# A change to a kernel

A Trainium2 kernel in Tile. Each change is traced through the code before it is run; then its result is given, and at the end why.

## The inputs

From the reference program:

~~~python
D_MODEL = 1024
BATCH = 1
SEQ = 512
DEPTH = 1
CHUNK = 64
GMLP_GROUPS = 8
GMLP_GROUP_DIM = 64
GMLP_WIDTH = GMLP_GROUPS * GMLP_GROUP_DIM
GMLP_BLOCK = 128
DIFF_HEADS = 8
DIFF_QK_DIM = 64
DIFF_V_DIM = 2 * DIFF_QK_DIM
DIFF_QK_WIDTH = DIFF_HEADS * 2 * DIFF_QK_DIM
DIFF_WIDTH = DIFF_HEADS * DIFF_V_DIM
Q_BLOCK = 128
N_GROUPS = 4
EXPERTS_PER_GROUP = 8
N_EXPERTS = N_GROUPS * EXPERTS_PER_GROUP
EXPERT_TOPK = 2
EXPERT_HIDDEN = 512
DISPATCH_BLOCK = 256
ALPHA = (2.0 * DEPTH) ** 0.25
BETA = (8.0 * DEPTH) ** -0.25
LN_EPS = 1e-5
RMS_EPS = 1e-5
OFF_U = 0
OFF_V = OFF_U + GMLP_WIDTH
OFF_Q = OFF_V + GMLP_WIDTH
OFF_K = OFF_Q + DIFF_QK_WIDTH
OFF_VAL = OFF_K + DIFF_QK_WIDTH
OFF_GA = OFF_VAL + DIFF_WIDTH
OFF_GB = OFF_GA + D_MODEL
IN_WIDTH = OFF_GB + D_MODEL
kernel_name = 'hybrid_gmlp_diffattn_hmoe_deepnorm'
~~~

The reference program's inputs, by name, type and shape:

~~~text
x: float32 [1, 512, 1024]
w_in: float32 [1, 1024, 6144]
b_in: float32 [1, 6144]
sg_ln_g: float32 [1, 512]
sg_ln_b: float32 [1, 512]
sg_w: float32 [1, 8, 128, 128]
sg_b: float32 [1, 8, 128]
w_branch_a: float32 [1, 512, 1024]
lam_q1: float32 [1, 64]
lam_k1: float32 [1, 64]
lam_q2: float32 [1, 64]
lam_k2: float32 [1, 64]
subln_g: float32 [1, 128]
w_branch_b: float32 [1, 1024, 1024]
w_out: float32 [1, 1024, 1024]
ln1_g: float32 [1, 1024]
ln1_b: float32 [1, 1024]
w_group: float32 [1, 1024, 4]
b_group: float32 [1, 4]
w_expert: float32 [1, 1024, 32]
b_expert: float32 [1, 32]
w_gate: float32 [1, 32, 1024, 512]
w_up: float32 [1, 32, 1024, 512]
w_down: float32 [1, 32, 512, 1024]
ln2_g: float32 [1, 1024]
ln2_b: float32 [1, 1024]
~~~

## The kernel

This version passes the check below. Parts that the changes do not touch are left out, as marked.

~~~python
import math
from contextlib import ExitStack
import concourse.bass as bass
import concourse.tile as tile
from concourse import mybir
from concourse.bass import ds
from concourse._compat import with_exitstack
F32 = mybir.dt.float32
F32R = mybir.dt.float32r
BF = mybir.dt.bfloat16
F16 = mybir.dt.float16
I32 = mybir.dt.int32
U32 = mybir.dt.uint32
AF = mybir.ActivationFunctionType
OP = mybir.AluOpType
AX = mybir.AxisListType.X
PS = bass.MemoryType.PSUM
T = 512
D = 1024
NT = 4
HEADS = 8
E = 32
FF = 512
CAP = 64
ALPHA = 2.0 ** 0.25
# ... lines 26 to 32 left out
def dram(ap, offset, dims):
    return bass.AP(tensor=ap.tensor, offset=ap.offset + offset, ap=dims)
@with_exitstack
def hybrid_block(ctx: ExitStack, tc: tile.TileContext, x, w_in, b_in, sg_ln_g, sg_ln_b, sg_w, sg_b,
                 w_branch_a, lam_q1, lam_k1, lam_q2, lam_k2, subln_g, w_branch_b, w_out,
                 ln1_g, ln1_b, w_group, b_group, w_expert, b_expert, w_gate, w_up, w_down,
# ... lines 39 to 41 left out
    V, S, G, P = nc.vector, nc.scalar, nc.gpsimd, nc.tensor
# ... lines 43 to 51 left out
    G.affine_select(out=ident, in_=ident, pattern=[[-1, 128]], compare_op=OP.not_equal, fill=1.0,
                    base=0, channel_multiplier=1)
    eps_c = const.tile([128, 1], F32, name="eps_c")
    G.memset(eps_c, EPS)
    def bcast(pool, src, off, n, name, **kw):
        t = pool.tile([128, n], F32, name=name, **kw)
        G.dma_start(t, dram(src, off, [[0, 128], [1, n]]))
# ... lines 59 to 65 left out
    def slot(tag, dtype=F32, shape=(128, 4, 512)):
# ... lines 67 to 86 left out
    def split(src, hi, lo):
        S.copy(hi, src)
        V.tensor_sub(lo, src, hi.bitcast(F32))
# ... lines 90 to 92 left out
    def wload(parts):
        raw = big.tile([128, 2, 512], F32, name="wraw", tag="raw", bufs=2)
        c = 0
        for src, row0, ld, col0, n in parts:
            nc.sync.dma_start(raw[:, :, c:c + n], dram(src, row0 * ld + col0, [[ld, 128], [128 * ld, 2], [1, n]]))
            c += n
        return raw
    def wsplit(raw, nsplit=3):
        w = slot(f"W{wcount[0] % nsplit}", F32R, [128, 2] + list(raw.shape[1:]))
        wcount[0] += 1
        split(raw, w[:, 0], w[:, 1])
# ... lines 104 to 108 left out
    for i in range(2):
        big.tile([128, 2, 512], F32, name="wraw", tag="raw", bufs=2)
# ... lines 111 to 115 left out
    def load_x(d):
        t = O[d // 4][:, d % 4].rearrange("p (t c) -> p t c", t=NT)
        nc.sync.dma_start(t, dram(x, d * 128, [[D, 128], [128 * D, NT], [1, 128]]))
# ... lines 119 to 135 left out
    G.iota(dist, pattern=[[-1, 512]], base=384, channel_multiplier=1, allow_small_or_imprecise_dtypes=True)
# ... lines 137 to 143 left out
    G.dma_start(brow[0:48, :], dram(b_in, 0, [[128, 48], [1, 128]]))
# ... lines 145 to 147 left out
    def bias_columns():
# ... lines 149 to 151 left out
        V.tensor_scalar(sub8, bcol[:, 48:49], 1.0 - LAM_INIT, None, op0=OP.mult)
# ... lines 153 to 155 left out
    for i, src in enumerate((lam_q1, lam_k1, lam_q2, lam_k2)):
        G.dma_start(lq[:, i, :], dram(src, 0, [[0, 128], [1, 64]]))
    def lambda_value():
        lscr, lsum, lexp = lbuf[:, 256:320], lbuf[:, 320:322], lbuf[:, 322:324]
        for i in range(2):
            V.scalar_tensor_tensor(lscr, lq[:, 2 * i], 1.0, lq[:, 2 * i + 1], op0=OP.mult, op1=OP.mult,
                                   accum_out=lsum[:, i:i + 1])
        S.activation(lexp, lsum, AF.Exp)
        V.tensor_scalar(lam, lexp[:, 0:1], lexp[:, 1:2], LAM_INIT, op0=OP.subtract, op1=OP.add)
# ... lines 165 to 172 left out
    def unit_load(i):
# ... lines 174 to 176 left out
        if isinstance(parts, int):
            u, k4 = divmod(parts, 8)
            uraw[i] = big.tile([128, 4, 256], F32, name="wraw", tag="raw", bufs=2)
            nc.sync.dma_start(uraw[i], dram(w_in, k4 * 512 * 6144 + OFF_VAL + u * 256,
# ... lines 181 to 204 left out
    def start_qk(acc, xs):
# ... lines 206 to 218 left out
        cs = [slice(c * 128, (c + 1) * 128) for c in range(4)]
        for kk in range(2):
            for c in range(4):
                for i in range(2):
                    P.matmul(acc[c], lhsT=hi[:, kk, cs[c]], rhs=xT[kk][i], start=kk == 0 and i == 0, stop=False)
# ... lines 224 to 230 left out
            for c in range(4):
                P.matmul(acc[c], lhsT=lo[:, kk, cs[c]], rhs=xT[kk][0], start=False, stop=False)
            step()
    def project_qk(u):
        acc = [bank("acc") for _ in range(4)]
        xs = {}
        for k2 in range(4):
# ... lines 238 to 249 left out
            for c in range(4):
                for kk in range(2):
                    k = 2 * k2 + kk
                    cs = slice(c * 128, (c + 1) * 128)
                    mm3(acc[c], hi[:, kk, cs], lo[:, kk, cs], xT[k][0], xT[k][1], k == 0, k == 7)
# ... lines 255 to 260 left out
    def take_qk(u, c, ps):
# ... lines 262 to 270 left out
        V.scalar_tensor_tensor(lo, ps, b, hi.bitcast(F32), op0=OP.add, op1=OP.subtract)
# ... lines 272 to 277 left out
        for dst, src in moves:
            nc.sync.dma_start(dst.bitcast(F32), src.bitcast(F32))
    def project_v(u):
# ... lines 281 to 283 left out
        raw = [bank("acc") for _ in range(2)]
        for k4 in range(2):
            hi, lo = unit(6 * u + 4 + k4)
            for t in range(NT):
                ts = slice(t * 128, (t + 1) * 128)
                o = raw[t // 2][:, (t % 2) * 256:(t % 2) * 256 + 256]
# ... lines 290 to 295 left out
                if k4 == 1 and t % 2:
                    t2 = t // 2
                    vf = qp.tile([128, 2, 256], F32, name="vf", bufs=1)
                    V.tensor_tensor(vf, raw[t2].rearrange("p (t c) -> p t c", t=2),
                                    bv[:, None, :].to_broadcast([128, 2, 256]), op=OP.add)
# ... lines 301 to 304 left out
    def head_bias(h):
        if h < HEADS:
            biases[h] = ap.tile([128, 512], F32, name="bias", tag="bias")
            G.tensor_scalar(biases[h], dist, -8.0 * 2.0 ** -(h + 1), None, op0=OP.mult)
    o32 = []
    def head_steps(base, h, QS, K1, kl, vh, vl, at_once=False):
# ... lines 311 to 313 left out
        def scores(qt):
# ... lines 315 to 323 left out
            for c in range(2):
                j = qt * 2 + c
                V.tensor_tensor_reduce(ee[qt][c], sp[c][:, :nk], biases[h][:, 512 - nk:], -0.125, 3e38, op0=OP.add,
# ... lines 327 to 332 left out
        def weights(qt):
            j, ra = slice(qt * 2, qt * 2 + 2), small["ra"]
            V.reciprocal(ra[:, j], small["sm"][:, j])
            V.tensor_scalar(ra[:, qt * 2 + 1:qt * 2 + 2], ra[:, qt * 2 + 1:qt * 2 + 2], lam, -1.0, op0=OP.mult, op1=OP.mult)
# ... lines 337 to 339 left out
        def differ(qt):
            ra = small["ra"]
            V.scalar_tensor_tensor(ee[qt][0], ee[qt][0], ra[:, qt * 2:qt * 2 + 1], ee[qt][1], op0=OP.mult, op1=OP.add)
        def transposed(g):
# ... lines 344 to 348 left out
            for i, (qt, kt) in enumerate(blocks):
# ... lines 350 to 354 left out
        def values():
# ... lines 356 to 358 left out
            for kt, g, c0, n in plan:
                for i, (l, r) in enumerate(((vh, 0), (vh, 1), (vl, 0))):
# ... lines 361 to 378 left out
        for i, qt in enumerate((3, 2, 1, 0)):
            plan += [(i + n, f(g, qt)) for n, g in ((4, differ), (3, scale), (2, weights), (1, exps))]
        for i, g in enumerate((2, 1, 0)):
# ... lines 382 to 395 left out
    def sublayer_norm(o32, pm):
# ... lines 397 to 404 left out
        V.scalar_tensor_tensor(hsel, hw[:, 0], 0.0, hw[:, 1], op0=OP.is_equal, op1=OP.add)
# ... lines 406 to 414 left out
        V.scalar_tensor_tensor(rms, rinv[:, 0], low[:, 1:2], rinv[:, 1], op0=OP.mult, op1=OP.add)
        on = []
        for h in range(HEADS):
            pb = bank("w")
            P.matmul(pb, lhsT=hsel[:, h], rhs=rms, start=True, stop=True)
            on.append(gp.tile([128, T], F32, name="on", bufs=2))
            V.scalar_tensor_tensor(on[h], o32[h], sub8, pb, op0=OP.mult, op1=OP.mult)
# ... lines 422 to 438 left out
    def project_uv(part, dst, manual):
# ... lines 440 to 451 left out
        for t in range(NT):
            V.tensor_tensor(dst[:, t], acc[t], buv, op=OP.add)
# ... lines 454 to 497 left out
    def norm_stats(pool, src, nchunk, name):
        st = pool.tile([128, nchunk, 6], F32, name=name + "st", bufs=2)
        for i in range(nchunk):
            V.bn_stats(st[:, i], src[:, i * 512:(i + 1) * 512])
        return norm_finish(pool, st, name)
    def norm_finish(pool, st, name):
        mv = pool.tile([128, 2], F32, name=name + "mv", bufs=2)
        V.bn_aggr(mv, st)
        rstd = pool.tile([128, 1], F32, name=name + "rstd", bufs=2)
        S.activation(rstd, mv[:, 1:2], AF.Sqrt, bias=eps_c)
        V.reciprocal(rstd, rstd)
        return mv[:, 0:1], rstd
    for t in range(NT):
        mean, rstd = norm_stats(gp, vv[:, t], 1, "sg")
        V.scalar_tensor_tensor(vv[:, t], vv[:, t], mean, sgg, op0=OP.subtract, op1=OP.mult)
        V.scalar_tensor_tensor(vv[:, t], vv[:, t], rstd, sgb, op0=OP.mult, op1=OP.add)
        split(vv[:, t], vvh[:, t], vvl[:, t])
    for g in range(8):
        pm = bank("w")
        gs = slice(g * 64, (g + 1) * 64)
        po = pm[:, :256].rearrange("p (n c) -> p n c", n=4)
        mm3(po, wsT[g // 4][0][:, g % 4], wsT[g // 4][1][:, g % 4], vvh[:, :, gs], vvl[:, :, gs], True, True)
        V.scalar_tensor_tensor(vv[:, :, gs], po, bs[:, g:g + 1], uu[:, :, gs], op0=OP.add, op1=OP.mult)
    for f in range(4):
        pt = bank("w")
        for t in range(NT):
            P.transpose(pt[:, t * 128:(t + 1) * 128], vv[:, t, f * 128:(f + 1) * 128], ident)
        split(pt, *zT[f])
    if "zT" in dbg:
        for f in range(4):
            nc.sync.dma_start(dbg["zT"][f], zT[f][0].bitcast(F32))
            nc.sync.dma_start(dbg["zTl"][f], zT[f][1].bitcast(F32))
    gm.close()
    g1.close()
    late2 = mkpool(ctx, "late2", "right")
    hp = mkpool(ctx, "hp", "left")
    h = [hp.tile([128, D], F32, name=f"h{t}") for t in range(NT)]
    sTp = mkpool(ctx, "sTp", "left")
    S_ = [slot(f"S{i}", F32R) for i in range(4)]
    sT = [(S_[f // 2][:, 2 * (f % 2)], S_[f // 2][:, 2 * (f % 2) + 1]) for f in range(8)]
    slot("E1")
    slot("E2")
    mv = mkpool(ctx, "mv", "left")
    p4 = ExitStack()
    rp0 = mkpool(p4, "rp0", "left")
    rq = mkpool(p4, "rq", "left")
    rz = mkpool(p4, "rz", "left")
    p3 = ExitStack()
    rp1 = mkpool(p3, "rp1", "left")
    def big4(i, name, shape=(128, 2, T)):
        return (rp1 if i else rp0).tile(list(shape), F32, name=name, tag=f"t{i}")
    big4(0, "part")
    LA = rq.tile([128, NT, 40], F32, name="LA")
    M8 = rq.tile([128, NT, 2, 8], F32, name="M8")
    wb = rq.tile([128, NT, E], F32, name="wb")
    gx = rq.tile([128, NT, 8], F32, name="gx")
    gw = rq.tile([128, 3, NT], F32, name="gw")
    G.memset(LA, -BIG)
    ring = ["E0", "E1", "E2", "O0", "O1", "O2", "O3", "Z0", "Z1", "X0", "X1", "X2", "X3", "S0", "S1"]
    chunks, loaded = {}, set()
    def ring_at(i):
        return ring[(i - 2) % len(ring)]
    NP = E // 2
    order = [(p, c) for p in range(NP - 2) for c in range(12)]
    for cs in ((0, 8), (8, 10), (10, 12)):
        order += [(p, c) for p in (NP - 2, NP - 1) for c in range(*cs)]
    where = {pc: i for i, pc in enumerate(order)}
    def chunk_load(dst, i, kk):
        p, c = order[i]
        if c < 8:
            src = dram((w_gate, w_up)[c // 4], (2 * p * D + 256 * (c % 4) + 128 * kk) * FF,
                       [[FF, 128], [D * FF, 2], [1, FF]])
        elif p < NP - 1 or c < 10:
            src = dram(w_down, (2 * p * FF + 256 * (c % 2) + 128 * kk) * D + 512 * ((c - 8) // 2),
                       [[D, 128], [FF * D, 2], [1, 512]])
        else:
            for j in range(2):
                nc.sync.dma_start(dst[:, j].rearrange("p (k c) -> p k c", k=4),
                                  dram(w_down, (2 * p + j) * FF * D + 512 + 256 * (c - 10) + 128 * kk,
                                       [[D, 128], [128 * D, 4], [1, 128]]))
            return
        nc.sync.dma_start(dst, src)
    held = {}
    def halves(tag):
        if tag not in held:
            if tag == "raw":
                held[tag] = [big.tile([128, 2, 512], F32, name="craw", tag="raw", bufs=2) for _ in range(2)]
            elif tag == "F1":
                held[tag] = [slot(tag, F32, (128, 2, 512))]
            else:
                c = slot(tag, F32, (128, 2, 2, 512))
                held[tag] = [c[:, kk] for kk in range(2)]
        return held[tag]
    def load_half(i, kk):
        if (i, kk) not in loaded:
            loaded.add((i, kk))
            if i not in chunks:
                chunks[i] = [None, None]
            if i == 1:
                chunks[i][kk] = halves(("F1", "raw")[kk])[kk]
            else:
                chunks[i][kk] = halves(ring_at(i) if i else "F0")[kk]
            chunk_load(chunks[i][kk], i, kk)
    def load_chunks(i0, i1):
        for i in range(i0, min(i1, 12 * (E // 2))):
            for kk in range(2):
                load_half(i, kk)
    def chunk(p, r, j, k):
        return chunks[where[p, r + k // 2]][k % 2][:, j]
    front = [(w_in, k2 * 256, 6144, OFF_GB, 512) for k2 in range(3, 4)]
    for n in range(2):
        if n:
            front += [(w_in, k2 * 256, 6144, OFF_GB + 512, 512) for k2 in range(4)]
        front += [(w_branch_b, k2 * 256, 1024, n * 512, 512) for k2 in range(4)]
        front += [(w_branch_a, k2 * 256, 1024, n * 512, 512) for k2 in range(2)]
        front += [(w_in, k2 * 256, 6144, OFF_GA + n * 512, 512) for k2 in range(4)]
    w_out0 = len(front)
    front += [(w_out, (v % 4) * 256, 1024, (v // 4) * 512, 512) for v in range(8)]
    raws, units = {}, {}
    def front_load(i):
        if i < len(front):
            raws[i] = wload([front[i]])
            c = i - w_out0 + 10
            if 5 <= c < 15:
                load_chunks(c, c + 1)
    def front_split(i):
        if i < len(front):
            v = i - w_out0
            if v >= 5:
                ring.append(f"W{wcount[0] % 3}")
            if v == 7:
                ring[-2:] = ["S2", ring[-2], "S3", ring[-1], "raw"]
            units[i] = wsplit(raws.pop(i))
    def front_unit(i):
        front_split(i + 2)
        front_load(i + 4)
        return units[i]
    desc = const.tile([128, 32], F32, name="desc")
    G.iota(desc, pattern=[[-1, 32]], base=32, channel_multiplier=0, allow_small_or_imprecise_dtypes=True)
    eid = const.tile([128, E], F32, name="eid")
    G.iota(eid, pattern=[[1, E]], base=0, channel_multiplier=0, allow_small_or_imprecise_dtypes=True)
    grp = const.tile([128, E], F32, name="grp")
    G.iota(grp.rearrange("p (g e) -> p g e", g=4), pattern=[[1, 4], [0, 8]], base=0, channel_multiplier=0,
           allow_small_or_imprecise_dtypes=True)
    io1 = const.tile([128, CAP], F32, name="io1")
    G.iota(io1, pattern=[[1, CAP]], base=1, channel_multiplier=0, allow_small_or_imprecise_dtypes=True)
    ones_b = const.tile([128, 128], BF, name="ones_b")
    G.memset(ones_b, 1.0)
    tri = const.tile([128, 128], BF, name="tri")
    G.affine_select(out=tri, in_=ones_b, pattern=[[1, 128]], compare_op=OP.is_gt, fill=0.0, base=0,
                    channel_multiplier=-1)
    sel = const.tile([128, NT, E], BF, name="sel")
    identb = const.tile([128, 128], F16, name="identb")
    V.tensor_copy(identb, ident)
    aux = const.tile([128, NT, E // 2, 8], F16, name="aux")
    for t in range(NT):
        G.memset(aux[:, t, :, 1], float(128 * t))
    G.iota(aux[:, :, :, 0], pattern=[[0, NT], [0, E // 2]], base=1, channel_multiplier=1,
           allow_small_or_imprecise_dtypes=True)
    wr = rz.tile([128, 8, 72], F32, name="wr")
    G.memset(wr, 0.0)
    nc.sync.dma_start(wr[:, :, 32:36], dram(w_group, 0, [[4, 128], [512, 8], [1, 4]]))
    nc.sync.dma_start(wr[:, :, 0:32], dram(w_expert, 0, [[32, 128], [128 * 32, 8], [1, 32]]))
    tmp = big4(2, "tmp")[:, 0]
    gbr, ones_f, br = tmp[0:16, 0:128], tmp[:, 128:256], tmp[:, 256:292]
    G.dma_start(gbr[0:8], dram(ln1_g, 0, [[128, 8], [1, 128]]))
    G.dma_start(gbr[8:16], dram(ln1_b, 0, [[128, 8], [1, 128]]))
    G.dma_start(br[:, 32:36], dram(b_group, 0, [[0, 128], [1, 4]]))
    G.dma_start(br[:, 0:32], dram(b_expert, 0, [[0, 128], [1, 32]]))
    G.memset(ones_f, 1.0)
    rc_ = rq.tile([128, 36], F32, name="rc")
    gbc = const.tile([128, 3, 8], F32, name="gbc")
    def fold_router():
# ... lines 671 to 673 left out
        V.tensor_scalar(gbc[:, 1], gbc[:, 0], 1.0 / HSCALE, None, op0=OP.mult)
        V.tensor_copy(gbc[:, 2], pgb[:, 8:16])
        V.tensor_tensor(wr[:, :, 36:72], wr[:, :, 0:36], gbc[:, 2, :, None].to_broadcast([128, 8, 36]), op=OP.mult)
        V.tensor_tensor(wr[:, :, 0:36], wr[:, :, 0:36], gbc[:, 0, :, None].to_broadcast([128, 8, 36]), op=OP.mult)
    def router_sums():
# ... lines 679 to 683 left out
        V.scalar_tensor_tensor(wc, psc[:, None, 0:36].to_broadcast([128, 8, 36]), -1.0 / D, wc, op0=OP.mult, op1=OP.add)
    def fm_product(us, rhs, tag, done=None, between={}):
        acc = [bank(tag) for _ in range(4)]
        for k2, u in enumerate(us):
            hi, lo = u if isinstance(u, tuple) else front_unit(u)
            for c in range(4):
                cs = slice(c * 128, (c + 1) * 128)
                for kk in range(2):
                    k = 2 * k2 + kk
                    mm3(acc[c], hi[:, kk, cs], lo[:, kk, cs], rhs[k][0], rhs[k][1], k == 0, k == len(rhs) - 1)
# ... lines 694 to 702 left out
        at = 11 * n
# ... lines 704 to 706 left out
            V.tensor_mul(pc[c], pc[c], ps)
        fm_product(range(at, at + 4) if n else gate_units + [units[0]], xT, "acc", gate_b)
        at += 4 if n else 1
        yield
        fm_product(range(at, at + 4), oT, "w", branch_b)
        prod = fm_product(range(at + 4, at + 6), zT, "acc", None, between)
        sgt = big4(2, "sg")
        def gate_a(c, ps):
            sg = sgt[:, c % 2]
            S.activation(sg, ps, AF.Sigmoid, bias=bcol[:, 32 + 4 * n + c:33 + 4 * n + c])
            V.tensor_mul(sg, sg, prod[c])
            hi, lo = sT[4 * n + c]
            G.tensor_add(pc[c], pc[c], sg)
            later(2, lambda: S.copy(hi, pc[c]))
            later(3, lambda: V.tensor_sub(lo, pc[c], hi.bitcast(F32)))
        fm_product(range(at + 6, at + 10), xT, "w", gate_a)
    front_load(0)
    front_split(0)
    front_load(1)
    front_load(2)
    first = branches(0, {(0, 1): fold_router, (1, 1): router_sums})
    next(first)
    front_split(1)
    front_load(3)
    front_split(2)
    front_load(4)
    with tc.manual_schedule():
        for _ in first:
            pass
        load_chunks(2, 5)
        for t in range(NT):
            nc.sync.dma_start(h[t], x[0, t * 128:(t + 1) * 128, :])
        for _ in branches(1, {}):
            pass
    p3.close()
    rx = mkpool(p4, "rx", "left")
    st1 = [rq.tile([128, 2, 6], F32, name=f"st1{t}") for t in range(NT)]
    warm = const.tile([128, 1], F32, name="warm")
    lgb1 = mv.tile([128, 2, 512], F32, name="lgb1", tag="xh")
    lg = [mv.tile([128, 512], F32, name="lg0", tag="ohT"), lgb1[:, 0]]
    lb = [mv.tile([128, 512], F32, name="lb0", tag="tok1"), lgb1[:, 1]]
    for n in range(2):
        for v, src in ((lg[n], ln1_g), (lb[n], ln1_b)):
            G.dma_start(v, dram(src, n * 512, [[0, 128], [1, 512]]))
            G.tensor_scalar(v, v, ALPHA, None, op0=OP.mult)
    hT0, hT1, hTs = {}, {}, {}
    def out_proj(acc, v, t):
        hi, lo = units[w_out0 + v]
        ts = slice(t * 128, (t + 1) * 128)
        for kk in range(2):
            k = 2 * (v % 4) + kk
            mm3(acc[t], sT[k][0][:, ts], sT[k][1][:, ts], hi[:, kk], lo[:, kk], k == 0, k == 7)
    def residual(acc, n, t):
        hn = h[t][:, n * 512:(n + 1) * 512]
        V.scalar_tensor_tensor(hn, hn, ALPHA, acc[t], op0=OP.mult, op1=OP.add)
    def stats(n, t):
        V.bn_stats(st1[t][:, n], h[t][:, n * 512:(n + 1) * 512])
    def transposes(n, t):
        pt = bank("acc")
        for i in range(4):
            P.transpose(pt[:, i * 128:(i + 1) * 128], h[t][:, n * 512 + i * 128:n * 512 + (i + 1) * 128], ident)
        if n:
            hT = rx.tile([128, 4, 128], F32, name="hT1")
        else:
            if t % 2 == 0:
                hTs[t // 2] = big4(0, "hT", (128, 2, 4, 128))
            hT = hTs[t // 2][:, t % 2]
        S.copy(hT, pt.rearrange("p (a b) -> p a b", a=4))
        return hT
    def logits_mm(n, t):
        pl = bank("acc")
        if n:
            P.matmul(pl[:, :36], lhsT=ident, rhs=LA[:, t, :36], start=True, stop=False)
        for d in range(4):
            P.matmul(pl[:, :36], lhsT=(hT1 if n else hT0)[t][:, d], rhs=wr[:, 4 * n + d, 0:36], start=not n and d == 0,
                     stop=d == 3)
        return pl
    def logits0(t):
        V.tensor_copy(LA[:, t, :36], logits_mm(0, t)[:, :36])
    def choose(t, pl, rstd):
        L, m8, o1 = LA[:, t], M8[:, t], O1[:, t]
        V.scalar_tensor_tensor(L[:, :36], pl[:, :36], rstd, rc_, op0=OP.mult, op1=OP.add)
        if "L" in dbg:
# ... lines 790 to 792 left out
        V.max(out=m8[:, 0], in_=L[:, 32:40])
        V.max_index(out=i8[:, 0], in_max=m8[:, 0], in_values=L[:, 32:40])
        V.tensor_scalar(M, grp, i8[:, 0, 0:1], -BIG, op0=OP.not_equal, op1=OP.mult)
        V.tensor_add(M, M, L[:, 0:32])
        V.max(out=m8[:, 1], in_=M)
        V.max_index(out=i8[:, 1], in_max=m8[:, 1], in_values=M)
        V.tensor_scalar(o1, eid, i8[:, 1, 0:1], None, op0=OP.is_equal)
        V.scalar_tensor_tensor(sel[:, t], eid, i8[:, 1, 1:2], o1, op0=OP.is_equal, op1=OP.add)
# ... lines 801 to 806 left out
    def rank(t, pr):
        V.scalar_tensor_tensor(RS[:, t], pr[:, :E], 1.0, sel[:, t], op0=OP.add, op1=OP.mult)
        V.tensor_tensor(oh0[:, t].rearrange("p (e s) -> p e s", e=2), io1[:, None, :].to_broadcast([128, 2, CAP]),
                        RS[:, t, 0:2, None].to_broadcast([128, 2, CAP]), op=OP.is_equal)
    def evacuate(pg, first=False):
        shape = (128, 8, 128)
        xe = big4(0, "xe", shape) if first else mv.tile(list(shape), F32, name="xe", tag="xh")
        for d in (3,4,0,5,1,6,2,7) if first else range(8):
            src = pg[d // 4][:, (d % 4) * 128:(d % 4 + 1) * 128]
            g, b = gbc[:, 0 if first else 1, d:d + 1], gbc[:, 2, d:d + 1]
            if d < 4:
                S.activation(xe[:, d], src, AF.Identity, bias=b, scale=g)
            else:
                V.tensor_scalar(xe[:, d], src, g, b, op0=OP.mult, op1=OP.add)
# ... lines 821 to 831 left out
    def gate_weights():
        gs, w1, w2 = [gw[:, i] for i in range(3)]
        V.tensor_reduce(gs, gx[:, :, 0:4], axis=AX, op=OP.add)
        ex = gx[:, :, 4]
        V.scalar_tensor_tensor(w1, ex, 1.0, gs, op0=OP.add, op1=OP.mult)
# ... lines 837 to 845 left out
        V.tensor_scalar(ax[:, :, :, 0], wv, WSCALE, None, op0=OP.mult)
        V.scalar_tensor_tensor(rv, wv, WSCALE, ax[:, :, :, 0], op0=OP.mult, op1=OP.subtract)
        V.tensor_copy(ax[:, :, :, 1], rv)
        V.tensor_sub(ax[:, :, :, 2], rv, ax[:, :, :, 1])
    mvs, rstds = {}, {}
    def aggregate1(t):
        mvs[t] = rq.tile([128, 2], F32, name="l1mv", bufs=2)
        V.bn_aggr(mvs[t], st1[t])
        rstds[t] = rq.tile([128, 1], F32, name="l1rstd", bufs=2)
        S.activation(rstds[t], mvs[t][:, 1:2], AF.Sqrt, bias=eps_c)
    def inverse1(t):
        V.reciprocal(rstds[t], rstds[t])
    def norm1(t):
        nb = rq.tile([128, 1], F32, name="l1nb", bufs=2)
        V.tensor_scalar(nb, mvs[t][:, 0:1], rstds[t], -1.0, op0=OP.mult, op1=OP.mult)
        S.activation(h[t], h[t], AF.Identity, bias=nb, scale=rstds[t])
    with tc.manual_schedule():
        S.activation(warm, eps_c, AF.Sqrt)
        load_chunks(0, 1)
        load_half(1, 0)
        acc0 = [bank("acc") for _ in range(NT)]
        for v in range(4):
            front_unit(w_out0 + v)
            for t in range(NT):
                out_proj(acc0, v, t)
                step()
        acc1 = [bank("w") for _ in range(NT)]
        front_split(w_out0 + 6)
        for t in range(NT):
            out_proj(acc1, 4, t)
            residual(acc0, 0, t)
            stats(0, t)
        front_split(w_out0 + 7)
        for t in range(NT):
            out_proj(acc1, 5, t)
            hT0[t] = transposes(0, t)
            if t:
                logits0(t - 1)
        load_chunks(15, 17)
        load_half(1, 1)
        load_half(22, 0)
        load_chunks(17, 18)
        pl = {}
        def rank_of(t):
            rank(t, rank_mm(t))
        for t in range(NT):
            out_proj(acc1, 6, t)
            if t:
                hT1[t - 1] = transposes(1, t - 1)
                norm1(t - 1)
            else:
                logits0(NT - 1)
            out_proj(acc1, 7, t)
            if t:
                pl[t - 1] = logits_mm(1, t - 1)
            residual(acc1, 1, t)
            stats(1, t)
            aggregate1(t)
            if t == 2:
                oh0 = rx.tile([128, NT, CAP * 2], F32, name="oh0")
            if t >= 2:
                rank_of(t - 2)
            if t:
                choose(t - 1, pl[t - 1], rstds[t - 1])
            inverse1(t)
        load_chunks(18, 22)
        t = NT - 1
        pg = [bank("w"), bank("w")]
        hT1[t] = transposes(1, t)
        norm1(t)
        gather0_mm(pg, 0)
        pl[t] = logits_mm(1, t)
        rank_of(t - 1)
        choose(t, pl[t], rstds[t])
        gather0_mm(pg, 1)
        gather0_mm(pg, 2, range(4))
        rank_of(t)
        gather0_mm(pg, 2, range(4, 8))
        gather0_mm(pg, 3)
        xe = evacuate(pg, True)
        gate_exps()
    def gate_up(p, xe, filler=None):
        pg, pu = bank("acc"), bank("acc")
        for o, base in ((pg, 0), (pu, 4)):
            ks = range(8) if p or base else (3,4,5,0,1,6,2,7)
            for k in ks:
                if filler and base and k % 2:
                    filler(k // 2)
                for j in range(2):
                    P.matmul(o[j * 64:(j + 1) * 64, :], lhsT=xe[:, k, j * 64:(j + 1) * 64],
                             rhs=chunk(p, base, j, k), start=k == ks[0], stop=k == ks[-1],
                             skip_group_check=True)
        if p:
            done = where[p, 7] + 1
            load_chunks(done - 8 + AHEAD, done + AHEAD)
        return pg, pu
    with tc.manual_schedule():
        gu = gate_up(0, xe)
        gate_weights()
    AHEAD = len(ring)
    p4.close()
    late3 = mkpool(ctx, "late3", "right")
    slot("E3")
    slot("E4")
    mw = mkpool(ctx, "mw", "left")
    HS = [late3.tile([128, 4, D], F16, name=f"hs{i}", tag=f"E{3 + i}") for i in range(2)]
    hs = {}
    y = h
    for tag in ("ohi", "olo"):
        mw.tile([128, 512], F32, name=tag, tag=tag)
    for i in range(2):
        mw.tile([128, NT, 2, CAP], F16, name="oh", tag="oh", bufs=2)
    def split_h(t):
        hs[t] = [HS[t // 2][:, 2 * (t % 2) + j] for j in range(2)]
        S.activation(hs[t][0], h[t], AF.Copy, scale=HSCALE)
        V.scalar_tensor_tensor(hs[t][1], h[t], HSCALE, hs[t][0], op0=OP.mult, op1=OP.subtract)
    def scale_h(eng, t, n):
        cs = slice(n * 512, (n + 1) * 512)
        eng.tensor_mul(y[t][:, cs], h[t][:, cs], lg[n])
        eng.tensor_add(y[t][:, cs], y[t][:, cs], lb[n])
    def one_hot(p):
        oh = mw.tile([128, NT, 2, CAP], F16, name="oh", tag="oh", bufs=2)
        V.tensor_tensor(oh, io1[:, None, None, :].to_broadcast([128, NT, 2, CAP]),
                        RS[:, :, 2 * p:2 * p + 2, None].to_broadcast([128, NT, 2, CAP]), op=OP.is_equal)
        return oh.rearrange("p t e s -> p t (e s)")
    def gather_mm(pg, ohf, d0, d1):
        for d in range(d0, d1):
            for t in range(NT):
                for j in range(2):
                    P.matmul(pg[d // 4][:, (d % 4) * 128:(d % 4 + 1) * 128], lhsT=hs[t][j][:, d * 128:(d + 1) * 128],
                             rhs=ohf[:, t], start=d % 4 == 0 and t == 0 and j == 0, stop=t == NT - 1 and j == 1,
                             skip_group_check=True)
    def slot_info(p, ohf, tag="w"):
        pi = bank(tag)
        for t in range(NT):
            P.matmul(pi[:, :8], lhsT=ohf[:, t], rhs=aux[:, t, p], start=t == 0, stop=t == NT - 1)
        tid = mw.tile([128, 1], F32, name="tid", bufs=2)
        ws = mw.tile([128, 1], F32, name="ws", bufs=2)
        V.tensor_reduce(tid, pi[:, 0:2], axis=AX, op=OP.add)
        V.tensor_reduce(ws[0:64], pi[0:64, 2:5], axis=AX, op=OP.add)
        V.tensor_reduce(ws[64:128], pi[64:128, 5:8], axis=AX, op=OP.add)
        return tid, ws
    def token_hot(tid):
        ohT = mv.tile([128, T], F32R, name="ohT", tag="ohT")
        V.tensor_scalar(ohT, tok1, tid, None, op0=OP.is_equal)
        return ohT
    def glu(pg, pu, scale=1.0 / WSCALE):
        sl = mw.tile([128, FF], F32, name="sl", tag="olo")
        S.activation(sl, pg, AF.Silu)
        V.scalar_tensor_tensor(sl, sl, scale, pu, op0=OP.mult, op1=OP.mult)
        return sl
    def glu_transpose(sl, tag="w", hT=None):
        pt = bank(tag)
        for f in range(4):
            P.transpose(pt[:, f * 128:(f + 1) * 128], sl[:, f * 128:(f + 1) * 128], ident)
        if hT is None:
            hT = mv.tile([128, 4, 128], F32, name="hT", tag="xh")
        S.copy(hT, pt.rearrange("p (a b) -> p a b", a=4))
        return hT
# ... lines 1005 to 1013 left out
    def down(p, n, hT, ws):
# ... lines 1015 to 1018 left out
        V.scalar_tensor_tensor(ol, po, ws, oh.bitcast(F32), op0=OP.mult, op1=OP.subtract)
        return oh, ol
    def combine(p, n, ohT, oh, ol):
        pcs = [bank("w") for _ in range(NT)]
        for i, o in enumerate((oh, ol)):
            for t in range(NT):
                P.matmul(pcs[t], lhsT=ohT[:, t * 128:(t + 1) * 128], rhs=o, start=i == 0, stop=i == 1)
# ... lines 1026 to 1028 left out
    def overflow():
        mx = nc.values_load(cnti[0:1, E:E + 1], min_val=0, max_val=T)
        with tc.If(mx > CAP):
            wov = O1
            V.scalar_tensor_tensor(wov, RS, float(CAP), Wm, op0=OP.is_gt, op1=OP.mult)
            ecur = mw.tile([128, 1], F32, name="ecur")
            V.memset(ecur, float(E + 1))
            with tc.For_i(0, E, 1) as e:
                V.tensor_scalar(ecur, ecur, -1.0, None, op0=OP.add)
                ce = nc.values_load(cnti[0:1, ds(e, 1)], min_val=0, max_val=T)
                with tc.If(ce > CAP):
                    for t in range(NT):
                        wc = mw.tile([128, 1], F32, name="wc")
                        scr = mw.tile([128, E], F32, name="oscr")
                        V.scalar_tensor_tensor(scr, desc, ecur, wov[:, t], op0=OP.is_equal, op1=OP.mult, accum_out=wc)
                        pgu = [bank("acc"), bank("acc")]
                        for d2 in range(2):
# ... lines 1046 to 1052 left out
                            for i in range(4):
                                d = 4 * d2 + i
                                V.tensor_scalar(hx[:, i], pt[:, i * 128:(i + 1) * 128], gbc[:, 1, d:d + 1],
                                                gbc[:, 2, d:d + 1], op0=OP.mult, op1=OP.add)
                            for i in range(4):
                                k = 4 * d2 + i
                                for src, o in ((w_gate, pgu[0]), (w_up, pgu[1])):
                                    for c in range(2):
                                        cs = slice(c * 256, (c + 1) * 256)
                                        w = mw.tile([128, 1, 256], F32, name="ow")
                                        G.dma_start(w, src[0][ds(e, 1), k * 128:(k + 1) * 128, cs]
                                                    .rearrange("o p f -> p o f"))
                                        P.matmul(o[:, cs], lhsT=hx[:, i], rhs=w[:, 0],
                                                 start=k == 0 and c == 0, stop=k == 7, skip_group_check=True)
                        aT = glu_transpose(glu(*pgu, 1.0), hT=mv.tile([128, 4, 128], F32, name="aT", tag="ohT"))
                        for n in range(2):
                            po = bank("acc")
                            for k in range(4):
                                for c in range(2):
                                    cs = slice(n * 512 + c * 256, n * 512 + (c + 1) * 256)
                                    w = mw.tile([128, 1, 256], F32, name="ow")
                                    G.dma_start(w, w_down[0][ds(e, 1), k * 128:(k + 1) * 128, cs]
                                                      .rearrange("o p f -> p o f"))
                                    P.matmul(po[:, c * 256:(c + 1) * 256], lhsT=aT[:, k], rhs=w[:, 0],
                                             start=k == 0 and c == 0, stop=k == 3, skip_group_check=True)
                            yn = y[t][:, n * 512:(n + 1) * 512]
                            V.scalar_tensor_tensor(yn, po, wc, yn, op0=OP.mult, op1=OP.add)
    st2 = [mw.tile([128, 3, 6], F32, name=f"st2{t}") for t in range(NT)]
    ones_r = mw.tile([1, 128], F32R, name="ones_r")
    zero_b = mw.tile([128, 128], BF, name="zero_b")
    cnti = const.tile([1, E + 1], I32, name="cnti")
    def counts():
        pn = bank("w")
        for t in range(NT):
            P.matmul(pn[:32, :E], lhsT=ones_b[:, :32], rhs=sel[:, t], start=t == 0, stop=t == NT - 1)
        V.tensor_copy(cnti[:, :E], pn[0:1, :E])
        V.tensor_reduce(cnti[:, E:E + 1], pn[0:1, :E], axis=AX, op=OP.max)
    warm2 = mw.tile([128, 1], F32, name="warm2")
    def ln2_params():
        l2 = halves(ring_at(12 * NP))
        for i, src in enumerate((ln2_g, ln2_b)):
            G.dma_start(l2[i][0:1], dram(src, 0, [[0, 1], [512, 2], [1, 512]]))
        return l2
    def row_parts(row, hi, lo):
        split(row, hi, lo)
        return hi, lo
    def spread(parts, pb, **kw):
        for i in range(2):
            P.matmul(pb, lhsT=ones_r, rhs=parts[i], start=i == 0, stop=i == 1 and not kw, **kw)
    pc = []
    def y_banks():
        pc.extend(bank("w") for _ in range(NT))
        return lambda t: P.matmul(pc[t], lhsT=ident, rhs=y[t][:, 512:], start=True, stop=False, skip_group_check=True)
    def pair(p, gu, ohf, nxt):
        tid, ws = slot_info(p, ohf)
        sl = glu(*gu)
# ... lines 1109 to 1118 stand in the diff
        combine(p, 0, ohT, *o0)
        o1 = down(p, 1, hT, ws)
# ... lines 1121 to 1126 stand in the diff
        nx2 = one_hot(p + 2) if p + 2 < NP else None
        if p != OVERFLOW_AFTER:
            gu = gate_up(p + 1, xe, y_banks() if p == NP - 3 else None)
        return gu, nxt, nx2, xe
    def last_pairs(gu, ohf, nxt):
        G.memset(ones_r.bitcast(F32), 1.0)
        G.memset(zero_b, 0.0)
        pp = (NP - 2, NP - 1)
        l2 = ln2_params()
        spare = [ring_at(12 * NP + i) for i in range(1, 5)]
        for tag in spare:
            held.pop(tag, None)
        ov = {}
        for n in range(2):
            v = slot(spare[n], F32R)
            ov[pp[0], n], ov[pp[1], n] = (v[:, 0], v[:, 1]), (v[:, 2], v[:, 3])
        hot = slot(spare[2], F32R)
        hTs = slot(spare[3])
        parts = {}
        for j in range(4):
            places = (ov[pp[j // 2], 0][j % 2], ov[pp[j // 2], 1][j % 2]) if j < 3 else (hot[:, 2], hot[:, 3])
            parts[j] = row_parts(l2[j // 2][0:1, j % 2], *[v[0:1] for v in places])
        ohT, ws, hT = {}, {}, {}
        def expand(p, gu, ohf, filler=()):
            tid, ws[p] = slot_info(p, ohf, "acc")
            sl = glu(*gu)
            for f in filler[:1]:
                f()
            i = p - pp[0]
            hT[p] = glu_transpose(sl, "acc", hTs[:, i].rearrange("p (a b) -> p a b", a=4))
            for f in filler[1:]:
                f()
            ohT[p] = hot[:, i]
            V.tensor_scalar(ohT[p], tok1, tid, None, op0=OP.is_equal)
        def split_out(p, n, po, cs):
            oh, ol = [v[:, cs] for v in ov[p, n]]
            S.activation(oh, po[:, cs], AF.Copy, scale=ws[p])
            V.scalar_tensor_tensor(ol, po[:, cs], ws[p], oh.bitcast(F32), op0=OP.mult, op1=OP.subtract)
# ... lines 1165 to 1180 left out
        def combine0(p, ts):
            for t in ts:
                p0 = bank("acc")
                for h in range(2):
                    P.matmul(p0, lhsT=ohT[p][:, t * 128:(t + 1) * 128], rhs=ov[p, 0][h], start=h == 0, stop=h == 1)
                V.tensor_add(y[t][:, 0:512], y[t][:, 0:512], p0)
        def combine1(p, cs, hs=range(2), stop=False):
            for h in hs:
                for t in range(NT):
                    P.matmul(pc[t][:, cs], lhsT=ohT[p][:, t * 128:(t + 1) * 128], rhs=ov[p, 1][h][:, cs],
                             start=False, stop=stop and h == 1, skip_group_check=True)
        def columns(po, m):
            p = pp[1]
            cs = slice(m * 128, (m + 1) * 128)
            for k in range(4):
                for j in range(2):
                    P.matmul(po[j * 64:(j + 1) * 64, cs], lhsT=hT[p][:, k, j * 64:(j + 1) * 64],
# ... lines 1198 to 1227 left out
    def finish(l2, shift, combine_rest):
# ... lines 1229 to 1238 left out
        def scaled(t):
            V.scalar_tensor_tensor(z[:, t], pc[t], mv2[:, t, 0:1], l2[0][:, 1], op0=OP.subtract, op1=OP.mult)
        def inverse(t):
            V.reciprocal(sc[:, t, 0:1], sc[:, t, 0:1])
        def offset(t):
            V.tensor_scalar(sc[:, t, 1:2], mv2[:, t, 0:1], sc[:, t, 0:1], -1.0, op0=OP.mult, op1=OP.mult)
        def diagonal(t):
            S.activation(diag[:, t], ident, AF.Copy, scale=sc[:, t, 0:1])
            P.matmul(pz[t], lhsT=diag[:, t], rhs=z[:, t], start=False, stop=True, skip_group_check=True)
        def store(t, n):
            cs = slice(n * 512, (n + 1) * 512)
            nc.sync.dma_start(out[0, t * 128:(t + 1) * 128, cs], y[t][:, cs])
        def first_pool(t):
            yn = y[t][:, 0:512]
            S.activation(yn, yn, AF.Identity, bias=sc[:, t, 1:2], scale=sc[:, t, 0:1])
            G.tensor_mul(yn, yn, l2[0][:, 0])
            G.tensor_add(yn, yn, l2[1][:, 0])
        def first_dve(t):
            yn = y[t][:, 0:512]
            V.scalar_tensor_tensor(yn, yn, mv2[:, t, 0:1], l2[0][:, 0], op0=OP.subtract, op1=OP.mult)
            V.scalar_tensor_tensor(yn, yn, sc[:, t, 0:1], l2[1][:, 0], op0=OP.mult, op1=OP.add)
        def second(t):
            S.copy(y[t][:, 512:], pz[t])
        def second_dve(t):
            V.scalar_tensor_tensor(y[t][:, 512:], z[:, t], sc[:, t, 0:1], pz[t], op0=OP.mult, op1=OP.add)
        def keep_warm(n):
            for i in range(n):
                P.matmul(pz[3], lhsT=zero_b, rhs=ones_b[:, None, :].to_broadcast([128, 4, 128]), start=False, stop=False,
                         skip_group_check=True)
        ops = dict(k=keep_warm, s=last_stats, q=root, z=scaled, r=inverse, o=offset, d=diagonal, p=first_pool, v=first_dve, c=second,
                   w=second_dve, x=lambda t: store(t, 1), y=lambda t: store(t, 0))
        for t in range(2):
            spread(shift, pz[t], skip_group_check=True)
        combine_rest()
        for t in range(2, NT):
            spread(shift, pz[t], skip_group_check=True)
        for op in 'k7 s0 q0 s1 q1 z0 r0 d0 o0 p0 z1 r1 d1 o1 c0 x0 k5 s2 q2 s3 q3 p1 c1 x1 y0 z2 r2 d2 z3 r3 d3 v2 y2 c2 x2 v3 y3 y1 c3 x3'.split():
            ops[op[0]](int(op[1:]))
    with tc.manual_schedule():
        load_chunks(0, AHEAD + 8)
        ohf = one_hot(0)
# ... lines 1280 to 1291 stand in the diff
            gu, ohf, nxt, xe = pair(p, gu, ohf, nxt)
    if "RS" in dbg:
        nc.sync.dma_start(dbg["RS"], RS)
        nc.sync.dma_start(dbg["Wm"], Wm)
    overflow()
    with tc.manual_schedule():
        gu = gate_up(OVERFLOW_AFTER + 1, xe)
        for p in range(OVERFLOW_AFTER + 1, NP - 2):
            gu, ohf, nxt, xe = pair(p, gu, ohf, nxt)
        finish(*last_pairs(gu, ohf, nxt))
_INS = ['x', 'w_in', 'b_in', 'sg_ln_g', 'sg_ln_b', 'sg_w', 'sg_b', 'w_branch_a', 'lam_q1', 'lam_k1', 'lam_q2',
        'lam_k2', 'subln_g', 'w_branch_b', 'w_out', 'ln1_g', 'ln1_b', 'w_group', 'b_group', 'w_expert', 'b_expert',
        'w_gate', 'w_up', 'w_down', 'ln2_g', 'ln2_b']
_OUTS = [((1, 512, 1024), 'float32')]
def kernel(**inputs):
    import numpy as _np
    import concourse.bacc as _bacc
    from concourse.bass_utils import run_bass_kernel_spmd as _run
    nc = _bacc.Bacc("TRN2", target_bir_lowering=False, num_devices=1, dynamic_dma_scratch_size=SCRATCH)
    arrays, args = {}, []
    for name in _INS:
        a = _np.ascontiguousarray(inputs[name])
        arrays[f"in_{name}_dram"] = a
        args.append(nc.dram_tensor(f"in_{name}_dram", a.shape, mybir.dt.from_np(a.dtype), kind="ExternalInput").ap())
    for i, (shape, dtype) in enumerate(_OUTS):
        dt = mybir.dt.from_np(_np.dtype(dtype))
        args.append(nc.dram_tensor(f"out_{i}_dram", shape, dt, kind="ExternalOutput").ap())
    with tile.TileContext(nc) as tc:
        hybrid_block(tc, *args)
    r = _run(nc, [arrays], core_ids=[0])
    got = tuple(r.results[0][f"out_{i}_dram"] for i in range(len(_OUTS)))
    return got[0]
~~~

## The check

Each version is built for the chip and then run in the instruction-level simulator with its race detector on. The run must end, and the outputs must be finite and agree with the reference within bounds. A version can fail by a data race, a semaphore race, a deadlock, NaN or inf, wrong values, a read of memory that it has not written, or a refusal by the build. The simulator fills memory that was never written with NaN and refuses most reads of bytes that still belong to an earlier tile. Tile gives a tile its slot at its first write; tiles of one tag take their slots in the order in which the code first writes them, while other ready work may be reordered; a deadlock over slots is found when the kernel is built.

## Change 1, to the kernel above

~~~diff
--- before.py
+++ after.py
@@ -1109,10 +1109,10 @@
         pg = [bank("acc"), bank("acc")]
         gather_mm(pg, nxt, 0, 2)
         hT = glu_transpose(sl)
+        ohT = token_hot(tid)
         if p == 0:
-            for t in range(1, NT):
+            for t in range(NT):
                 scale_h(V, t, 0)
-        ohT = token_hot(tid)
         gather_mm(pg, nxt, 2, 4)
         o0 = down(p, 0, hT, ws)
         gather_mm(pg, nxt, 4, 6)
@@ -1121,6 +1121,9 @@
         load_chunks(12 * p + 8 + AHEAD, 12 * (p + 1) + AHEAD)
         gather_mm(pg, nxt, 6, 8)
         xe = evacuate(pg)
+        if p == 0:
+            for t in range(NT):
+                scale_h(V, t, 1)
         combine(p, 1, ohT, *o1)
         if p == 0:
             counts()
@@ -1280,12 +1283,6 @@
         for t in range(NT):
             split_h(t)
         nxt = one_hot(1)
-        for t in range(3):
-            scale_h(G, t, 1)
-        for t in range(3, NT):
-            scale_h(V, t, 1)
-        for t in range(1):
-            scale_h(V, t, 0)
         tok1 = mv.tile([128, T], F32, name="tok1", tag="tok1")
         G.iota(tok1, pattern=[[1, T]], base=1, channel_multiplier=0, allow_small_or_imprecise_dtypes=True)
         for p in range(OVERFLOW_AFTER + 1):
~~~

### Trace

1. Hunks in order.
 - In `pair`, `ohT = token_hot(tid)` moves ahead of the p == 0 scaling. That scaling grows from t = 1..3 to t = 0..3. It touches tags "ohT" and "tok1" of pool `mv`, and h columns 0:512.
 - In `pair`, `scale_h(V, t, 1)` for t = 0..3 is added after `evacuate(pg)` and before `combine(p, 1, ...)`. It touches tag "xh" and h columns 512:1024.
 - Before the pair loop, three GpSimd calls and one Vector call with n = 1, and one Vector call with n = 0, are removed.

2. Coverage and values. Columns 0:512 were scaled for t = 0 before the loop and for t = 1..3 inside; now all four are scaled inside. Columns 512:1024 were scaled by G for t = 0..2 and by V for t = 3; now V scales all four. Each half is still scaled once. `split_h(t)` reads unscaled h earlier in the code, and its hs copies feed the gathers. `combine(p, 0, ...)` follows the n = 0 scaling and `combine(p, 1, ...)` follows the n = 1 scaling. `y_banks` reads y only at p == NP - 3 = 13. The arithmetic closes.

3. Operands. `scale_h` uses `eng.tensor_mul` and `eng.tensor_add` on [128, 512] F32 SBUF tiles. V already ran both calls for t = 3, so no shape or memory type is new. Space does not grow, because no tile is added.

4. Where do the scale factors live? `lg[0]` is `mv.tile(..., name="lg0", tag="ohT")`, 2048 bytes per partition. `lb[0]` has tag "tok1", 2048 bytes. `lg[1]` and `lb[1]` are `lgb1[:, 0]` and `lgb1[:, 1]`, tag "xh", 4096 bytes. Later tiles of the same tags are `ohT` in `token_hot`, `tok1`, and `hT` and `xe`, the last two under "xh". None passes `bufs`. The body of `mkpool` is left out. Neighbouring rotating tiles such as tid, ws and `oh` write `bufs=2` explicitly, which fits a default of one slot per tag.

5. Does the old order fit one slot? `G.iota(tok1, ...)` needs the slot of `lb[0]`, whose last readers were V's `scale_h(V, 3, 0)` in pair 0. G waits there while V proceeds to those calls, which need nothing from tok1. V then reaches `token_hot`, with `lg[0]` and `lb[0]` both finished. All readers of `lgb1` were before the loop, so `hT` could take "xh". The old placement is therefore consistent with one slot.

6. New order on V in pair 0, for tags "ohT" and "tok1": `slot_info`, the multiply in `glu`, then `V.tensor_scalar(ohT, tok1, tid, ...)`, then `scale_h(V, 0..3, 0)`. The first writes `ohT`, so it needs the release of `lg[0]`. Four multiplies with `lg[0]` are still behind it on the same engine. It also reads tok1, whose iota on G needs the release of `lb[0]`; the four adds with `lb[0]` are behind it too. VectorE's queue is strict FIFO, as the Trainium skill's PSUM page states. Inside `manual_schedule` the code order of V then gives token_hot -> scale_h -> token_hot, a cycle, and a second one through G.iota.

7. Tag "xh". `glu_transpose(sl)` does `S.copy(hT, ...)` into an "xh" tile. With one slot it needs `lgb1` released, but that release now needs `scale_h(V, 3, 1)` after `evacuate(pg)`. Before it on V stands the subtract of `down(p, 0, hT, ws)`, which needs `po`. The lines of `down` that make `po` are left out; it takes hT as its argument. V's wait reaches PE, then S.copy, then V's later scaling. `evacuate` itself also writes an "xh" tile with V for d >= 4, ahead of that scaling. This is another cycle.

8. Could more slots save it? With two, `ohT` could take a free slot and tok1 another, and `xe` could follow the released `hT`. Could reordering save it? The scalings depend only on h, lg and lb, so a free scheduler might lift them above `token_hot`. Neither is shown by a printed line: the block is under `tc.manual_schedule()`, and the pool's default is not visible. Step 5 shows an order arranged exactly for one slot.

9. Other places. `combine` adding to y after scaling is the same engine and tile, tracked by dependencies. Pair 1 onward sees no lg or lb. Removing G's work before the iota removes no needed value.

10. Weighing. The first cycle met is `hT` on "xh" or `ohT` on "ohT", both in pair 0, and both hold on every schedule that keeps code order per engine. A slot cycle is found while the kernel is built, before any value exists. The forecast is a deadlock over slots; the remaining doubt is the unseen buffer count and how strictly the schedule keeps code order.

Verdict before the run: it deadlocks (chance of passing: 8 in 100).

### Result

The version deadlocked.

~~~text
DeadlockException: Deadlock detected!
Tile tok1_4385 (needed by I-4386, InstIota from kernel.py::1287) is waiting for a slot of tag 'tok1' (without tag= or offset=, a tile's tag is its name) of pool 'mv' (bufs=1); all of that tag's slots are held by lb0_3744.
Tile hT_4423 (needed by I-4424, InstTensorCopy from kernel.py::1003) is waiting for a slot of tag 'xh' of pool 'mv' (bufs=1); all of that tag's slots are held by lgb1_3742.
If the tiles on a line above must be live at the same time, raise bufs= for their tag or give some of them another tag.
  line 1316, in kernel: with tile.TileContext(nc) as tc:
~~~

## Trying a fix

Steps 6 and 7 found it: `hT_4423` needs the one "xh" slot, held by `lgb1_3742` until the late n = 1 scaling; `tok1_4385` waits for `lb0_3744`, whose adds follow `token_hot`. The patch puts the n = 1 scaling ahead of the copy into `hT` and the n = 0 scaling ahead of `token_hot`.

~~~diff
--- before.py
+++ after.py
@@ -1109,9 +1109,12 @@
         pg = [bank("acc"), bank("acc")]
         gather_mm(pg, nxt, 0, 2)
+        if p == 0:
+            for t in range(NT):
+                scale_h(V, t, 1)
         hT = glu_transpose(sl)
-        ohT = token_hot(tid)
         if p == 0:
             for t in range(NT):
                 scale_h(V, t, 0)
+        ohT = token_hot(tid)
         gather_mm(pg, nxt, 2, 4)
         o0 = down(p, 0, hT, ws)
@@ -1122,7 +1125,4 @@
         gather_mm(pg, nxt, 6, 8)
         xe = evacuate(pg)
-        if p == 0:
-            for t in range(NT):
-                scale_h(V, t, 1)
         combine(p, 1, ohT, *o1)
         if p == 0:
~~~

The last reads of `lgb1` now stand before the copy into `hT`, and those of `lg[0]` and `lb[0]` before `token_hot`, so no scaling waits on a tile that needs its slot. Both halves are still scaled once, on Vector, inside pair 0 and before their combines. No tile or byte is added. The remaining risk is a dependency in the left-out lines, which is small because the kernel already had most of this order. Chance of passing: 94 in 100.

The patched version passed the check.

The run confirms that both reported waits end and that the values hold; the patched version was not run on a chip. The patch cures the fault and keeps all scaling on Vector inside pair 0. It gives up the early `token_hot` and the n = 1 scaling after `evacuate(pg)`. With one slot the copy into `hT` waits for that scaling in every version; in the patched order that wait can end. Neither reordering was tested alone. The message also offers more `bufs` or another tag.

## Why change 1 failed

Tile's release rule, which the message does not state, decides the case: a tile keeps its slot until its last access, here a read. With one slot per tag, the next tile's first write waits for those reads, so the reads must not wait for that write. In change 1 they did: the adds with `lb[0]` stood on Vector behind `token_hot`, which reads `tok1`, and the n = 1 scalings stood behind Vector work of `down` that depends on `hT`. Before the change the n = 1 scalings and `scale_h(V, 0, 0)` preceded the loop, and the other n = 0 scalings preceded `token_hot`.

On a chip. The build stops while the instructions are being ordered, so no program exists and nothing reaches a chip.

The trace in hindsight. Steps 5 to 7 decided it and hold, with the right cause and both reported tags. Step 6's chain "token_hot -> scale_h -> token_hot" over tag `ohT` follows from the code, but the message does not report it. Steps 4 and 8 rested on the left-out `mkpool`; the message settles bufs=1. Step 7 rested partly on the left-out lines of `down`. The result also settles step 8's doubt about reordering: it did not save the build. Step 4's list of later tiles is incomplete: `aT` in `overflow` also has tag "ohT". It comes after pair 0's `ohT` and has no part in the fault. The trace's further cycle at `evacuate` was not reported; in the patched version the n = 1 scalings stand before `glu_transpose` and `evacuate(pg)`, so it lacks that cycle.

To carry over. When a change moves the last accesses of a tile later, list the later tiles that share its tag. Check that none of those accesses has to wait, through data or through the order kept on an engine, for the first write of a tile that must take the slot they hold.
